# A change to a kernel

A Trainium2 kernel in Tile for eight cores. Each change is traced through the code before it is run; then its result is given, and at the end why.

## The inputs

From the reference program:

~~~python
D_MODEL = 1024
BATCH = 1
SEQ = 512
DEPTH = 2
CHUNK = 64
Q_BLOCK = 128
N_MIXERS = 3
D_FF = 2816
EPS = 1e-6
A_HEADS = 8
A_KV_HEADS = 2
A_GROUP = A_HEADS // A_KV_HEADS
A_HEAD_DIM = 128
IDX_HEADS = 8
IDX_DIM = 64
TOPK_MAX = 256
A_SIZES = (A_HEADS * A_HEAD_DIM, A_KV_HEADS * A_HEAD_DIM, A_KV_HEADS * A_HEAD_DIM, IDX_HEADS * IDX_DIM, IDX_DIM, IDX_HEADS)
B_HEADS = 8
B_HEAD_DIM = 128
B_SIZES = (B_HEADS * B_HEAD_DIM, B_HEADS * B_HEAD_DIM, B_HEADS * B_HEAD_DIM, B_HEADS, B_HEADS * B_HEAD_DIM)
C_HEADS = 4
C_KEY_DIM = D_MODEL // 2
C_VAL_DIM = D_MODEL
C_HK = C_KEY_DIM // C_HEADS
C_HV = C_VAL_DIM // C_HEADS
C_GATE_RANK = 16
C_GATE_TAU = 16.0
C_SIZES = (C_KEY_DIM, C_KEY_DIM, C_VAL_DIM, C_VAL_DIM, C_GATE_RANK)
N_A = len(range(0, DEPTH, N_MIXERS))
N_B = len(range(1, DEPTH, N_MIXERS))
N_C = len(range(2, DEPTH, N_MIXERS))
kernel_name = "hybrid_dsa_fox_gla_macaron_adaln"
_drawn_inputs = setup_float32
def setup_float32(seed: int = 0) -> dict:
    key = jax.random.key(0)
    ks = jax.random.split(key, 24)
    nrm = lambda k, shape, s: jax.random.normal(k, shape, jnp.float32) * s
    D = D_MODEL
    return {
        "x": nrm(ks[0], (BATCH, SEQ, D), 1.0),
        "c": nrm(ks[1], (BATCH, D), 1.0),
        "mod_w": nrm(ks[2], (DEPTH, D, 9 * D), 0.5 * D ** -0.5),
        "mod_b": nrm(ks[3], (DEPTH, 9 * D), 0.02),
        "ffn1_w_gu": nrm(ks[4], (DEPTH, D, 2 * D_FF), D ** -0.5),
        "ffn1_w_down": nrm(ks[5], (DEPTH, D_FF, D), D_FF ** -0.5),
        "ffn2_w_gu": nrm(ks[6], (DEPTH, D, 2 * D_FF), D ** -0.5),
        "ffn2_w_down": nrm(ks[7], (DEPTH, D_FF, D), D_FF ** -0.5),
        "post_gain": 1.0 + nrm(ks[8], (DEPTH, D), 0.02),
        "dsa_w_in": nrm(ks[9], (N_A, D, sum(A_SIZES)), D ** -0.5),
        "dsa_q_gain": 1.0 + nrm(ks[10], (N_A, A_HEAD_DIM), 0.02),
        "dsa_k_gain": 1.0 + nrm(ks[11], (N_A, A_HEAD_DIM), 0.02),
        "dsa_w_out": nrm(ks[12], (N_A, A_HEADS * A_HEAD_DIM, D), (A_HEADS * A_HEAD_DIM) ** -0.5),
        "fox_w_in": nrm(ks[13], (N_B, D, sum(B_SIZES)), D ** -0.5),
        "fox_f_bias": jax.random.uniform(ks[14], (N_B, B_HEADS), jnp.float32, 1.0, 4.0),
        "fox_q_gain": 1.0 + nrm(ks[15], (N_B, B_HEAD_DIM), 0.02),
        "fox_k_gain": 1.0 + nrm(ks[16], (N_B, B_HEAD_DIM), 0.02),
        "fox_w_out": nrm(ks[17], (N_B, B_HEADS * B_HEAD_DIM, D), (B_HEADS * B_HEAD_DIM) ** -0.5),
        "gla_w_in": nrm(ks[18], (N_C, D, sum(C_SIZES)), D ** -0.5),
        "gla_w_gate_up": nrm(ks[19], (N_C, C_GATE_RANK, C_KEY_DIM), C_GATE_RANK ** -0.5),
        "gla_b_gate": nrm(ks[20], (N_C, C_KEY_DIM), 0.1),
        "gla_o_gain": 1.0 + nrm(ks[21], (N_C, C_HV), 0.02),
        "gla_w_out": nrm(ks[22], (N_C, C_VAL_DIM, D), C_VAL_DIM ** -0.5),
    }
def setup_float32(seed=0):
    import zlib
    import numpy as np
    out = dict(_drawn_inputs(seed))
    spreads = {}
    factors = {'dsa_q_gain': 8.0, 'dsa_k_gain': 8.0, 'fox_q_gain': 21.596, 'fox_k_gain': 8.0}
    for name, (base, spread) in spreads.items():
        noise = np.random.default_rng([zlib.crc32(name.encode()), seed]).standard_normal(out[name].shape)
        drawn = base * np.exp(spread * noise) if base else spread * noise
        out[name] = __import__('jax').numpy.asarray(drawn.astype(out[name].dtype))
    for name, factor in factors.items():
        out[name] = (out[name] * factor).astype(out[name].dtype)
    return out
def setup_inputs():
    return {k: jnp.asarray(v).astype(jnp.bfloat16) for k, v in setup_float32(0).items()}
~~~

## The kernel

This version passes the check below. Parts that the changes do not touch are left out, as marked.

~~~python
import numpy as np
import ml_dtypes
import concourse.bass as bass
from concourse import mybir
AX = ("core_a", "core_b", "hbm")
RG = [list(range(8))]
F32 = mybir.dt.float32
F16 = mybir.dt.float16
BF = mybir.dt.bfloat16
ACT = mybir.ActivationFunctionType
ALU = mybir.AluOpType
AXX = mybir.AxisListType.X
EPS = 1e-6
NEG = -1e30
L_A2A = 2.8
L_AG = 2.5
L_KK = 2.0
HOP = 0.13
FILL = 0.6
def input_shard_spec():
    return {
        "ffn1_w_down": (None, AX, None),
        "ffn2_w_down": (None, AX, None),
    }
def tile_of(x):
    return x.tensor.name if hasattr(x, "tensor") else None
def size_of(ap):
    m = 1
    for d in ap.shape[1:]:
        m *= d
    return m
class Clocked:
    log = []
    def __init__(self, engine, kind):
        self.engine, self.kind = engine, kind
    def __getattr__(self, name):
        f = getattr(self.engine, name)
        def call(out, *args, **kw):
# ... lines 39 to 53 left out
            r = [x for x in map(tile_of, args + tuple(v for k, v in kw.items() if k != "accum_out")) if x]
            Clocked.log.append((self.kind, t, w, r))
            return f(out, *args, **kw)
        return call
class At:
    def __init__(self, t):
        self.t = t
POLL = object()
BULK = object()
def kernel(tc, ins, outs):
    nc = tc.nc
# ... lines 65 to 87 left out
    same = (row[:, None] == row[None, :]).astype(np.float32)
# ... lines 89 to 93 left out
    with tc.sbuf_pool(name="wt", bufs=1) as wt, \
# ... lines 95 to 97 left out
        epsc = st.tile([128, 1], F32, name="epsc")
        nc.vector.memset(epsc[:], EPS)
        rows = st.tile([32, 128], BF, name="rows")
        nc.vector.memset(rows[:], 0.0)
        nc.scalar.dma_start(out=rows[0:8, :], in_=ins["c"][0].rearrange("(k p) -> k p", p=128))
        ident_b = st.tile([128, 128], BF, name="ident_b")
# ... lines 104 to 107 left out
        xr = wt.tile([64, 1024], BF, name="xr", tag="wo1")
        chain = []
        def load(dst, src, free=False, **kw):
            d = nc.sync.dma_start(out=dst, in_=src, **kw)
            if not free:
                if len(chain) >= 2:
                    tc.add_manual_dep(d.ins, chain[-2].ins.name,
                                      mybir.DependencyInfo(mybir.DependencyClass.Sync, mybir.DependencyReason.DATA),
                                      reason="bounded loads in flight")
                chain.append(d)
        mod_groups = [(0, 0, 3), (0, 24, 6), (1, 0, 9)]
        mod_t, mod_b = [], []
        def mod_load(gi):
            layer, t0, T = mod_groups[gi]
            t = wt.tile([128, 8, T * 128], BF, name=f"modw{gi}", tag=("sh8", "sh12", "sh18")[gi])
            src = ins["mod_w"][layer].rearrange("(k p) f -> p k f", p=128)
            n = (1, 4, 8)[gi]
            for i in range(n):
                ks = slice(8 // n * i, 8 // n * (i + 1))
                load(t[:, ks], src[:, ks, bass.ds(pid * (T * 128) + t0 * 128, T * 128)], free=gi == 0)
            b = st.tile([1, T * 128], BF, name=f"modb{gi}")
            load(b[:], ins["mod_b"][layer:layer + 1, bass.ds(pid * (T * 128) + t0 * 128, T * 128)], free=gi == 0)
            mod_t.append(t)
            mod_b.append(b)
        ffn_w = {}
        def ffn_load(layer, which):
            g = wt.tile([128, 8, 352], BF, name=f"wg{layer}{which}", tag="wg", bufs=2)
            u = wt.tile([128, 8, 352], BF, name=f"wu{layer}{which}", tag="wu", bufs=2)
            d = wt.tile([128, 3, 1024], BF, name=f"wd{layer}{which}", tag="wd", bufs=2)
            src = ins[f"ffn{which}_w_gu"][layer].rearrange("(k p) f -> p k f", p=128)
            for t, o in ((g, 0), (u, 2816)):
                for k in (0, 4):
                    load(t[:, k:k + 4], src[:, k:k + 4, bass.ds(pid * 352 + o, 352)])
            sd = ins[f"ffn{which}_w_down"][layer]
            load(d[:, 0:2, :], sd[0:256, :].rearrange("(k p) d -> p k d", p=128))
            load(d[:96, 2, :], sd[256:352, :])
            ffn_w[(layer, which)] = (g, u, d)
# ... lines 145 to 149 left out
        widx = wt.tile([128, 8, 584], BF, name="widx")
        wiw = st.tile([128, 8, 8], BF, name="wiw")
        for i in range(2):
            load(widx[:, 4 * i:4 * i + 4], din[:, 4 * i:4 * i + 4, 1536:2120])
        wdup = wt.tile([128, 8, 9, 2, 64], BF, name="wdup", tag="sh18")
        mod_load(1)
        am_b = st.tile([128, 2, 128], BF, name="am_b")
        load(am_b[:], c_am[bass.ds(pid * 128, 128), :].rearrange("p (h n) -> p h n", h=2))
        fc_f = st.tile([128, 292], F32, name="fc_f")
        load(fc_f[:], c_fc[:, :])
        ii_f = fc_f[:, 0:32]
        wqkv = wt.tile([128, 3, 8, 128], BF, name="wqkv", tag="sh8")
# ... lines 162 to 165 left out
        ee_b = st.tile([128, 4, 224], BF, name="ee_b")
        load(ee_b[:], c_ee[:, :].rearrange("p (q n) -> p q n", q=4))
        wo0 = wt.tile([128, 1, 1024], BF, name="wo0")
# ... lines 169 to 171 left out
        ident = st.tile([128, 128], F16, name="ident")
        nc.vector.tensor_copy(ident[:], ident_b[:])
        ones_d = st.tile([128, 128], BF, name="ones_d")
        nc.vector.memset(ones_d[:], 1.0 / 1024)
        ones_h = st.tile([128, 128], BF, name="ones_h")
        nc.vector.memset(ones_h[:], 1.0 / 128)
        ones_64 = st.tile([128, 128], F16, name="ones_64")
        nc.vector.memset(ones_64[:], 1.0 / 64)
        one2 = st.tile([1, 2], F16, name="one2")
        nc.vector.memset(one2[:], 0.0)
        nc.vector.memset(one2[:, 0:1], 1.0)
        one1 = st.tile([1, 1], F32, name="one1")
        nc.vector.memset(one1[:], 1.0)
        PB = {"a": 2, "b": 2}
        cur = [0]
        written, used, freed, rings = {}, {}, {}, {}
        def ring(t, tag, bufs):
            q = rings.setdefault(tag, [])
            name = tile_of(t[:])
            if len(q) >= bufs:
                freed[name] = used.get(q[-bufs], 0.0) + HOP
            q.append(name)
            return t
        def pt(shape, dt=F32, tag="a"):
            t = tag if tag == "b" else tag + str(cur[0])
            return ring(ps.tile(shape, dt, name="ps_" + t, tag=t, bufs=PB[tag]), t, PB[tag])
        oacc = ps.tile([128, 2, 256], F32, name="oacc", bufs=1)
        idle = ps.tile([128, 512], F32, name="idle", bufs=1)
        zeros = st.tile([128, 512], BF, name="zeros")
        nc.vector.memset(zeros[:], 0.0)
        PE, DV, AC = Clocked(nc.tensor, "pe"), Clocked(nc.vector, "dve"), Clocked(nc.scalar, "act")
        def own(shape, dt, name, bufs=1):
            return ring(wk.tile(shape, dt, name=name + str(cur[0]), bufs=bufs), name + str(cur[0]), bufs)
        tri_b = cm_b = wf = wff = fb = wo1 = None
        def late_loads_fn():
            nonlocal tri_b, cm_b, wf, wff, fb, wo1
            tri_b = st.tile([128, 384], BF, name="tri_b")
            load(tri_b[:], c_tri[:, :])
            cm_b = st.tile([128, 128], BF, name="cm_b")
            load(cm_b[:], c_cm[:, :])
            fin = ins["fox_w_in"][0].rearrange("(k p) f -> p k f", p=128)
            wf = wt.tile([128, 4, 8, 128], BF, name="wf", tag="sh8")
            for i, o in enumerate((2048, 1024, 0, 3080)):
                load(wf[:, i], fin[:, :, bass.ds(pid * 128 + o, 128)])
            wff = st.tile([128, 8], BF, name="wff")
            load(wff[:].unsqueeze(2), fin[:, :, bass.ds(pid + 3072, 1)], allow_slow_non_contiguous=True)
            fb = st.tile([128, 1], BF, name="fb")
            load(fb[:], ins["fox_f_bias"][0:1, bass.ds(pid, 1)].to_broadcast([128, 1]))
            wo1 = wt.tile([128, 1, 1024], BF, name="wo1", tag="wo1")
            load(wo1[:, 0], ins["fox_w_out"][0][bass.ds(pid * 128, 128), :])
            ffn_load(1, 2)
        cps = pt([128, 8], BF, "b")
        PE.transpose(cps[:], rows[0:8], ident_b[0:8, 0:8])
        ccol = st.tile([128, 8], F32, name="ccol")
        DV.tensor_copy(ccol[:], cps[:])
        condf = st.tile([128, 8], F32, name="condf")
# ... lines 228 to 232 left out
        cond = st.tile([128, 8, 2], F16, name="cond")
        DV.tensor_copy(cond[:, :, 0], condf[:])
        DV.tensor_tensor(cond[:, :, 1], condf[:], cond[:, :, 0], ALU.subtract)
        xs = [st.tile([128, 8, 32], F32, name=f"xs{h}") for h in range(2)]
# ... lines 237 to 239 left out
        for h in range(2):
            DV.tensor_copy(xs[h][:], xps[:, :, 32 * h:32 * h + 32])
        def allgather(dst, src, stream=None):
            with tc.collective(replica_groups=RG, shared_outs=[dst], sems=1, stream=stream) as cc:
                n = cc.remote_dma_broadcast_einops(dst, src, remote_sem=cc.sems[0], repeat="R p f -> S p R f")
                cc.wait_inc(cc.sems[0], n, acquire=[dst])
        def alltoall(dst, src, stream=None):
            with tc.collective(replica_groups=RG, shared_outs=[dst], sems=1, stream=stream) as cc:
                n = cc.remote_dma_broadcast_einops(dst, src, remote_sem=cc.sems[0], rearrange="R p S f -> S p R f")
                cc.wait_inc(cc.sems[0], n, acquire=[dst])
        mods = [[st.tile([128, 8], F32, name=f"mods{l}{j}") for j in range(9)] for l in range(2)]
        def mod_compute(gi):
            layer, t0, T = mod_groups[gi]
            p = pt([128, T, 2], F32, "b")
            for t in range(T):
                for k in range(8):
                    PE.matmul(p[:, t, :], mod_t[gi][:, k, 128 * t:128 * t + 128], cond[:, k, :],
                                     start=(k == 0), stop=False)
                PE.matmul(p[:, t, :], mod_b[gi][:, 128 * t:128 * t + 128], one2[:], start=False, stop=True)
            yield 0.0
            psb = wk.tile([128, T, 2], F32, name="modsb")
            DV.tensor_copy(psb[:], p[:])
            o = wk.tile([128, T], F32, name=f"modo{gi}", bufs=1)
            DV.tensor_tensor(o[:], psb[:, :, 0], psb[:, :, 1], ALU.add)
            g = st.tile([128, 8, T], F32, name=f"modg{gi}")
            allgather(g[:], o[:], "m")
            return g
        def mod_finish(gi, g):
            layer, t0, T = mod_groups[gi]
            gf = g[:].rearrange("p r t -> p (r t)")
            for j in range(t0 // 8, (t0 + 8 * T) // 8):
                s = gf[:, 8 * j - t0:8 * j - t0 + 8]
                m = mods[layer][j]
                if j in (1, 4, 7):
                    DV.tensor_scalar(m[:], s, 1.0, None, ALU.add)
                elif j in (2, 8):
                    DV.tensor_scalar(m[:], s, 0.5, None, ALU.mult)
                else:
                    DV.tensor_copy(m[:], s)
        def mcol(layer, j, dt):
            return mods[layer][j][:, dt:dt + 1]
        def mvec(layer, j):
            return mods[layer][j][:].unsqueeze(2).to_broadcast([128, 8, 32])
        def rstd(src):
            sq = own([128, 8, 32], BF, name="sq")
            AC.activation(sq[:], src, ACT.Square)
            yield 0.0
            ms = pt([128, 32], F32, "b")
            for dt in range(8):
                PE.matmul(ms[:], ones_d[:], sq[:, dt, :], start=(dt == 0), stop=(dt == 7))
            yield 0.0
            r = own([128, 32], F32, name="rstd")
            rq = wk.tile([128, 32], F32, name="rq")
            AC.activation(rq[:], ms[:], ACT.Ln, bias=epsc[:])
            AC.activation(r[:], rq[:], ACT.Exp, scale=-0.5)
            yield 0.0
            return r
        def bc_r(r):
            return r[:].unsqueeze(1).to_broadcast([128, 8, 32])
        def norm_mod(layer, j, h, split=False):
            t = own([128, 8, 32], F32, name="nt")
            DV.tensor_tensor(t[:], xs[h][:], mvec(layer, j + 1), ALU.mult)
            yield None
            r = yield from rstd(xs[h][:])
            t2 = wk.tile([128, 8, 32], F32, name="nt2")
            DV.tensor_tensor(t2[:], t[:], bc_r(r), ALU.mult)
            hown = own([128, 8, 32], F16, name="hown")
            lo = None
            if not split:
                DV.tensor_tensor(hown[:], t2[:], mvec(layer, j), ALU.add)
            else:
                hf = wk.tile([128, 8, 32], F32, name="hf", bufs=1)
                lo = own([128, 8, 32], F16, name="hlo")
                DV.tensor_tensor(hf[:], t2[:], mvec(layer, j), ALU.add)
                DV.tensor_copy(hown[:], hf[:])
                DV.tensor_tensor(lo[:], hf[:], hown[:], ALU.subtract)
            G = own([128, 8, 256], F16, name="G", bufs=2)
            allgather(G[:], hown[:].rearrange("p a b -> p (a b)"), h)
            return G, hown, lo
        def gview(G, dt):
            return G[:].rearrange("p r (a b) -> p r a b", a=8)[:, :, dt, :]
        def rb(ap):
            return ap.rearrange("p (r b) -> p r b", r=8)
        def logistic(dst, src):
            AC.activation(dst, src, ACT.Exp, scale=-1.0)
            AC.activation(dst, dst, ACT.Ln, bias=1.0)
            AC.activation(dst, dst, ACT.Exp, scale=-1.0)
        def down_rs(layer, j_gate, h, d, rhs):
            send = own([128, 8, 8, 32], F16, name="send")
            def evac(pair, p):
                for q in range(2):
                    dt = 2 * pair + q
                    dst = send[:, :, dt, :]
                    src = p[:, q].rearrange("p (s b) -> p s b", s=8)
                    if q == 0:
                        AC.activation(dst, src, ACT.Copy, scale=mcol(layer, j_gate, dt))
                    else:
                        DV.tensor_scalar(dst, src, mcol(layer, j_gate, dt), None, ALU.mult)
            last = None
            for pair in range(4):
                yield BULK
                p = pt([128, 2, 256], F32, "a")
                for q in range(2):
                    dt = 2 * pair + q
                    for ft, (a, m) in enumerate(rhs):
                        PE.matmul(p[:, q], d[:m, ft, 128 * dt:128 * dt + 128], a,
                                  start=(ft == 0), stop=(ft == len(rhs) - 1))
                end = yield None
                if last:
                    yield At(last[2])
                    evac(*last[:2])
                    yield None
                last = (pair, p, end)
            yield At(last[2])
            evac(*last[:2])
            recv = own([128, 8, 256], F16, name="recv")
            alltoall(recv[:], send[:].rearrange("p s a b -> p s (a b)"), h)
            yield L_A2A
            acc = pt([128, 256], F32, "b")
            for r in range(8):
                PE.matmul(acc[:], ident[:], recv[:, r, :], start=(r == 0), stop=(r == 7))
            yield 0.0
            xv = xs[h][:].rearrange("p a b -> p (a b)")
            DV.tensor_tensor(xv, xv, acc[:], ALU.add)
            yield 0.0
        def ffn(layer, which, h, G, j_gate):
            g, u, d = ffn_w[(layer, which)]
            rhs = []
            def gate(p, aT, m):
                gx = own([128, 256], F32, name="gx")
                DV.tensor_scalar(gx[:m], p[:m, 0, :], -40.0, None, ALU.max)
                w2 = own([128, 256], F32, name="gu")
                DV.tensor_tensor(w2[:m], gx[:m], p[:m, 1, :], ALU.mult)
                s = own([128, 256], F32, name="silu")
                logistic(s[:m], gx[:m])
                yield 0.0
                DV.tensor_tensor(aT[:m, :], w2[:m], s[:m], ALU.mult)
            last = None
            for ft in range(3):
                m = 128 if ft < 2 else 96
                yield BULK
                aT = own([128, 256], F16, name=f"aT{ft}_")
                p = pt([128, 2, 256], F32, "a")
                for w_i, w in enumerate((g, u)):
                    if w_i:
                        yield None
                        yield BULK
                    for k in range(8):
                        PE.matmul(rb(p[:m, w_i, :]), w[:, k, 128 * ft:128 * ft + m], gview(G, k),
                                  start=(k == 0), stop=(k == 7))
                end = yield None
                if last:
                    yield At(last[3])
                    yield from gate(*last[:3])
                    yield None
                last = (p, aT, m, end)
                rhs.append((aT[:m, :], m))
            yield At(last[3])
            yield from gate(*last[:3])
            yield 0.0
            yield from down_rs(layer, j_gate, h, d, rhs)
        def proj(w, G):
            p = pt([128, 256], F32, "a")
            for k in range(8):
                PE.matmul(rb(p[:]), w[:, k, :], gview(G, k), start=(k == 0), stop=(k == 7))
            return p
        def headnorm_a(p):
            sq = own([128, 256], BF, name="hsq", bufs=2)
            AC.activation(sq[:], p[:], ACT.Square)
            return sq
        def headnorm_b(p, sq, gain, o):
            ms = pt([128, 256], F32, "b")
            PE.matmul(ms[:], ones_h[:], sq[:], start=True, stop=True)
            yield 0.0
            r = own([128, 256], F32, name="hr")
            AC.activation(r[:], ms[:], ACT.Ln, bias=epsc[:])
            AC.activation(r[:], r[:], ACT.Exp, scale=-0.5)
            yield 0.0
            DV.scalar_tensor_tensor(o, p[:], gain, r[:], ALU.mult, ALU.mult)
        def qkv(wq, wk_, wv, G, h, gq, gk, qn, knv):
            yield BULK
            pq = proj(wq, G)
            end = yield None
            yield BULK
            pk = proj(wk_, G)
            endk = yield None
            yield At(end)
            sq = headnorm_a(pq)
            yield 0.0
            yield from headnorm_b(pq, sq, gq, qn)
            yield BULK
            pv = proj(wv, G)
            endv = yield None
            yield At(endk)
            sk = headnorm_a(pk)
            yield 0.0
            yield from headnorm_b(pk, sk, gk, knv)
            yield At(endv)
            vf = own([128, 256], F16, name="vf")
            DV.tensor_copy(vf[:], pv[:])
            yield 0.0
            vp = pt([128, 2, 128], F16, "b")
            for b in range(2):
                PE.transpose(vp[:, b, :], vf[:, 128 * b:128 * b + 128], ident[:])
            yield 0.0
            vT = st.tile([128, 2, 128], F16, name=f"vT{h}")
            DV.tensor_copy(vT[:], vp[:])
            yield 0.0
            return vT
        def softmax(i, S):
            n = 128 * (i + 1)
            nm = own([128, 1], F32, name="nm")
            DV.tensor_reduce(nm[:], S[:, 0:n], AXX, ALU.max, negate=True)
            yield 0.0
            P = own([128, 512], F16, name="P", bufs=2)
            sm = own([128, 1], F32, name="sm", bufs=2)
            AC.activation(P[:, 0:n], S[:, 0:n], ACT.Exp, bias=nm[:], accum_out=sm[:])
            return P, sm
        def pv_apply(i, P, sm, vTs, oT):
# ... lines 459 to 467 left out
            PT = own([128, 4, 128], F16, name="PT")
# ... lines 469 to 473 left out
        def attend(h, logits, vTs):
            oT = oacc[:, h]
            sms = []
            for b in range(2):
                S = pt([128, 512], F32, "a")
# ... lines 479 to 489 left out
        def dup_index_weights():
            for k in range(0, 8, 2):
                for cp in range(2):
                    DV.tensor_copy(wdup[:, k:k + 2, :, cp, :], widx[:, k:k + 2, 0:576].rearrange("p k (h d) -> p k h d", d=64))
                yield 0.3
            DV.tensor_copy(wiw[:], widx[:, :, 576:584])
        kn0 = st.tile([128, 512], F16, name="kn0")
        D = {"KK": {}, "vT": {}}
        def dsa(h):
# ... lines 499 to 517 left out
            KK = st.tile([128, 8, 64], F16, name=f"KK{h}")
            allgather(KK[:], kk[:].rearrange("p a b -> p (a b)"), ("k", h))
            def landed():
                yield 0.8 + L_KK
                D["KK"][h] = KK
            spawn(landed())
            yield None
            qp = pt([128, 8, 2, 32], F32, "a")
            for hd in range(8):
                if hd % 4 == 0:
                    yield BULK
                for k in range(8):
                    PE.matmul(qp[:, hd].rearrange("p a b -> p (a b)"), wdup[:, k, hd].rearrange("p a b -> p (a b)"), hl[:, k].rearrange("p a b -> p (a b)"), start=(k == 0), stop=(k == 7))
# ... lines 531 to 538 left out
                                         wiw[:, k].rearrange("p (g t) -> p g t", t=4)[:, :, q],
                                         start=(n == 0), stop=(n == 15))
                        n += 1
            M["index", h] = 1
            yield 0.0
            qf = own([128, 8, 32], F32, name="qf")
            AC.copy(qf[:], qp[:, :, 1, :])
            yield 0.0
            DV.tensor_tensor(qf[:], qf[:], qp[:, :, 0, :], ALU.add)
# ... lines 548 to 550 left out
            iw = own([128, 2], F32, name="iw")
            DV.tensor_scalar(iw[:], wps[:], 8 ** -0.5 * 64 ** -0.5, None, ALU.mult)
            yield 0.0
            while h not in D["KK"] or 0 not in D["KK"]:
                yield POLL
            sp = pt([128, 128], F32, "a")
            rls = []
            for g in range(2):
                dp = pt([128, 512], F32, "a")
                for kh in range(h + 1):
                    kview = D["KK"][kh][:].rearrange("p r (z b) -> p r z b", z=2)
# ... lines 562 to 580 left out
            qn = st.tile([128, 256], F16, name=f"qn{h}")
            def select():
# ... lines 583 to 627 left out
                e = yield None
                DV.tensor_tensor_scan(pre[:np_], eq[:np_], eq[:np_], 0.0, ALU.add, ALU.max)
                e2 = yield None
                yield At(max(e, e2))
                room = own([128, 1], F32, name="room")
                DV.tensor_scalar(room[:np_], bp[:np_], 128.5, None, ALU.add)
                yield 0.0
                DV.scalar_tensor_tensor(pre[:np_], pre[:np_], room[:np_], eq[:np_], ALU.is_le, ALU.mult)
                yield 0.0
                bias = own([128, 128], BF, name="tkbias")
                DV.scalar_tensor_tensor(bias[:np_], pre[:np_], -1.0, gt[:np_], ALU.add, ALU.add)
                MB = wk.tile([np_, 8, 128], BF, name=f"MB{h}", bufs=1)
                allgather(MB[:], bias[:np_], h)
                yield L_KK + 0.2 * h
                return MB
            def project():
                D["vT"][h] = yield from qkv(wqkv[:, 0], wqkv[:, 1], wqkv[:, 2], G, h, qgs[:, 0:1], cols[:, 25:26], qn[:],
                                            kn0[:, 256 * h:256 * h + 256])
            spawn(project())
            MB = yield from select()
            while h not in D["vT"] or 0 not in D["vT"]:
                yield POLL
            def logits(S, b, n):
                PE.matmul(S[:, 0:n], qn[:, 128 * b:128 * b + 128], kn0[:, 0:n], start=True, stop=False)
                for q in range(n // 128):
                    for j in range(4):
                        PE.matmul(S[:, 128 * q:128 * q + 128], ee_b[0:np_, q, 96 - 32 * j:224 - 32 * j], MB[:, 4 * b + j, :],
                                  start=False, stop=(q == n // 128 - 1 and j == 3))
# ... lines 656 to 660 left out
        kn1 = st.tile([128, 512], F16, name="kn1")
        ncum = st.tile([128, 512], F16, name="ncum")
        X = {"vT": {}, "nh": {}, "cum": {}}
        def fox(h):
            G, _, _ = yield from norm_mod(1, 3, h)
# ... lines 666 to 674 left out
            qn = st.tile([128, 256], F16, name=f"qn{h}")
            def forget():
                zt = pt([128, 2], F32, "b")
                for b in range(2):
                    PE.matmul(zt[:, b:b + 1], zr[:, 128 * b:128 * b + 128], one1[:], start=True, stop=True)
                yield 0.0
                z = own([128, 2], F32, name="fz")
                DV.tensor_tensor(z[:], zt[:], fb[:].to_broadcast([128, 2]), ALU.add)
                a = own([128, 2], F32, name="fa")
                DV.scalar_tensor_tensor(a[:], z[:], -1.0, z[:], ALU.mult, ALU.max)
                yield 0.0
                AC.activation(a[:], a[:], ACT.Exp, scale=-1.0)
                AC.activation(a[:], a[:], ACT.Ln, bias=1.0)
                DV.tensor_scalar(z[:], z[:], 0.0, None, ALU.min)
                yield 0.0
                nlf = own([128, 2], F32, name="nlf")
                DV.tensor_tensor(nlf[:], a[:], z[:], ALU.subtract)
                nh = st.tile([128, 2, 2], F16, name=f"nh{h}")
                DV.tensor_copy(nh[:, 0, :], nlf[:])
                DV.tensor_tensor(nh[:, 1, :], nlf[:], nh[:, 0, :], ALU.subtract)
                X["nh"][h] = nh
                yield 0.0
                while 0 not in X["nh"]:
                    yield POLL
                cp = pt([128, 256], F32, "b")
                terms = [(X["nh"][0], tt, slice(0, 256), slice(128, 384)) for tt in range(2)] if h else []
                terms += [(nh, 0, slice(0, 256), slice(0, 256)), (nh, 1, slice(128, 256), slice(0, 128))]
                for ti, (src, tt, oc, tcs) in enumerate(terms):
                    for s in range(2):
                        PE.matmul(cp[:, oc], src[:, s, tt:tt + 1].to_broadcast([128, 128]), tri_b[:, tcs],
                                         start=(ti == 0 and s == 0), stop=(ti == len(terms) - 1 and s == 1))
                yield 0.0
                nv = ncum[:, 256 * h:256 * h + 256]
                DV.tensor_copy(nv, cp[:])
                DV.tensor_tensor(nv[64:128], cp[64:128], nv[64:128], ALU.subtract)
                yield 0.0
                X["cum"][h] = 1
            spawn(forget())
            X["vT"][h] = yield from qkv(wf[:, 2], wf[:, 1], wf[:, 0], G, h, qgs[:, 1:2], cols[:, 27:28], qn[:],
                                        kn1[:, 256 * h:256 * h + 256])
            yield BULK
            pg = proj(wf[:, 3], G)
            yield 0.0
            sg = own([128, 256], F32, name="sg")
            DV.tensor_scalar(sg[:], pg[:], -40.0, None, ALU.max)
            yield 0.0
            logistic(sg[:], sg[:])
            yield None
            while 0 not in X["vT"] or h not in X["cum"]:
                yield POLL
            def logits(S, b, n):
                PE.matmul(S[:, 0:n], qn[:, 128 * b:128 * b + 128], kn1[:, 0:n], start=True, stop=False)
                PE.matmul(S[:, 0:n], ones_64[:], ncum[:, 0:n], start=False, stop=False)
                PE.matmul(S[:, n - 128:n], ident_b[:], cm_b[:], start=False, stop=True)
            oT = yield from attend(h, logits, X["vT"])
            o = own([128, 256], F16, name="o")
            DV.tensor_tensor(o[:], oT, sg[:], ALU.mult)
            yield 0.0
            yield from down_rs(1, 5, h, wo1, [(o[:], 128)])
        def post(layer, h):
            pg = cols[:, 8 + 8 * layer:16 + 8 * layer].unsqueeze(2).to_broadcast([128, 8, 32])
            t = own([128, 8, 32], F32, name="nt")
            DV.tensor_tensor(t[:], xs[h][:], pg, ALU.mult)
            r = yield from rstd(xs[h][:])
            dst = xs[h] if layer == 0 else own([128, 8, 32], BF, name="xb")
            DV.tensor_tensor(dst[:], t[:], bc_r(r), ALU.mult)
            yield 0.0
            return dst
        def final(h):
            xb = yield from post(1, h)
            op = pt([32, 8, 128], BF, "b")
            for dt in range(8):
                PE.transpose(op[:, dt, :], xb[:, dt], ident_b[:])
            yield 0.0
            ob = wk.tile([32, 1024], BF, name="ob", bufs=1)
            DV.tensor_copy(ob[:], op[:].rearrange("p a b -> p (a b)"))
            full = wt.tile([32, 8, 1024], BF, name="full", tag="sh18")
            allgather(full[:], ob[:], h)
            nc.sync.dma_start(out=out[0, 256 * h:256 * h + 256, :].rearrange("(r i) d -> i r d", r=8), in_=full[:])
            yield 0.0
        live = []
        free = {"pe": 0.0, "dve": 0.0, "act": 0.0}
        class Stream:
            def __init__(self, gen, h, ready):
                self.gen, self.h, self.ready, self.send, self.rank, self.bulk = gen, h, ready, None, len(order), False
                order.append(self)
        order = []
        active = [None]
        def spawn(gen):
            live.append(Stream(gen, cur[0], active[0].end))
        def advance(s):
            gap = s.ready - free["pe"]
            if gap > 0.5:
                for _ in range(min(int(gap * FILL / 0.22), 40)):
                    nc.tensor.matmul(idle[:], zeros[:, 0:128], zeros[:], start=True, stop=True)
                free["pe"] = s.ready
            cur[0] = s.h
            active[0] = s
            s.end = s.ready
            Clocked.log.clear()
            try:
                y = s.gen.send(s.send)
            except StopIteration:
                live.remove(s)
                y = None
            end, kind = s.ready, None
            for e, d, w, r in Clocked.log:
                t = max(free[e], s.ready) if kind is None else free[e]
                for x in r:
                    if x in written:
                        te, ke = written[x]
                        t = max(t, te + (0.0 if ke == e == "pe" else HOP))
                for x in w:
                    t = max(t, freed.get(x, 0.0))
                t += d
                free[e] = t
                for x in w:
                    written[x] = (t, e)
                for x in w + r:
                    used[x] = t
                end = max(end, t)
                kind = e
            t = end
            s.send = s.end = t
            s.bulk = y is BULK
            if y is POLL:
                s.ready = t + 0.2
            elif isinstance(y, At):
                s.ready = max(s.ready, y.t)
            elif y is not None and y is not BULK:
                s.ready = t + (HOP if kind else 0.0) + y
        def drive(gen):
            while True:
                try:
                    next(gen)
                except StopIteration as e:
                    return e.value
        def run():
            while live:
                advance(min(live, key=lambda s: (max(s.ready, free["pe"] if s.bulk else 0.0), s.rank)))
        M = {}
        def mod_stream():
            yield 4.0
            yield from dup_index_weights()
            yield At(12.5)
            g = yield from mod_compute(1)
            yield L_KK
            mod_finish(1, g)
            M[1] = 1
            while ("index", 0) not in M or ("index", 1) not in M:
                yield POLL
            mod_load(2)
            yield 18.0
            g = yield from mod_compute(2)
            yield L_KK
            mod_finish(2, g)
            M[2] = 1
            while ("mixed", 1) not in M:
                yield POLL
            late_loads_fn()
        def stream(h):
            yield from ffn(0, 1, h, first[h], 2)
            while 1 not in M:
                yield POLL
            yield from dsa(h)
            M["mixed", h] = 1
            G, _, _ = yield from norm_mod(0, 6, h)
            yield L_AG
            yield from ffn(0, 2, h, G, 8)
            yield from post(0, h)
            while 2 not in M:
                yield POLL
            G, _, _ = yield from norm_mod(1, 0, h)
            yield L_AG
            yield from ffn(1, 1, h, G, 2)
            yield from fox(h)
            G, _, _ = yield from norm_mod(1, 6, h)
            yield L_AG
            yield from ffn(1, 2, h, G, 8)
            yield from final(h)
        ET = mybir.EngineType
        with tc.manual_schedule(engines={ET.PE, ET.DVE, ET.Activation}):
            first = []
            for h in range(2):
# ... lines 859 to 862 left out
                G = own([128, 8, 256], F16, name="G", bufs=2)
# ... lines 864 to 876 left out
            cols = st.tile([128, 32], F32, name="cols")
            DV.tensor_copy(cols[:], cps2[:])
            qgs = st.tile([128, 2], F32, name="qgs")
            DV.tensor_scalar(qgs[:, 0:1], cols[:, 24:25], 128 ** -0.5, None, ALU.mult)
            DV.tensor_scalar(qgs[:, 1:2], cols[:, 26:27], 128 ** -0.5, None, ALU.mult)
            free.update(pe=0.0, dve=0.0, act=0.0)
            for h, gen in enumerate((stream(0), stream(1), mod_stream())):
                live.append(Stream(gen, min(h, 1), 0.0))
            run()
~~~

## The check

Each version is built for the chip and then run in the instruction-level simulator with its race detector on. The run must end, and the outputs must be finite and agree with the reference within bounds. A version can fail by a data race, a semaphore race, a deadlock, NaN or inf, wrong values, a read of memory that it has not written, or a refusal by the build. The simulator fills memory that was never written with NaN and refuses most reads of bytes that still belong to an earlier tile. Tile gives a tile its slot at its first write; tiles of one tag take their slots in the order in which the code first writes them, while other ready work may be reordered; a deadlock over slots is found when the kernel is built.

## Change 1, to the kernel above

~~~diff
--- before.py
+++ after.py
@@ -56,9 +56,11 @@
             return f(out, *args, **kw)
         return call
 class At:
-    def __init__(self, t):
+    def __init__(self, *t):
         self.t = t
-POLL = object()
+class Wait:
+    def __init__(self, *keys):
+        self.keys = keys
 BULK = object()
 def kernel(tc, ins, outs):
     nc = tc.nc
@@ -289,7 +291,7 @@
                 PE.matmul(ms[:], ones_d[:], sq[:, dt, :], start=(dt == 0), stop=(dt == 7))
             yield 0.0
             r = own([128, 32], F32, name="rstd")
-            rq = wk.tile([128, 32], F32, name="rq")
+            rq = own([128, 32], F32, name="rq")
             AC.activation(rq[:], ms[:], ACT.Ln, bias=epsc[:])
             AC.activation(r[:], rq[:], ACT.Exp, scale=-0.5)
             yield 0.0
@@ -301,14 +303,14 @@
             DV.tensor_tensor(t[:], xs[h][:], mvec(layer, j + 1), ALU.mult)
             yield None
             r = yield from rstd(xs[h][:])
-            t2 = wk.tile([128, 8, 32], F32, name="nt2")
+            t2 = own([128, 8, 32], F32, name="nt2")
             DV.tensor_tensor(t2[:], t[:], bc_r(r), ALU.mult)
             hown = own([128, 8, 32], F16, name="hown")
             lo = None
             if not split:
                 DV.tensor_tensor(hown[:], t2[:], mvec(layer, j), ALU.add)
             else:
-                hf = wk.tile([128, 8, 32], F32, name="hf", bufs=1)
+                hf = own([128, 8, 32], F32, name="nt2")
                 lo = own([128, 8, 32], F16, name="hlo")
                 DV.tensor_tensor(hf[:], t2[:], mvec(layer, j), ALU.add)
                 DV.tensor_copy(hown[:], hf[:])
@@ -520,6 +522,7 @@
             def landed():
                 yield 0.8 + L_KK
                 D["KK"][h] = KK
+                flag("KK", h)
             spawn(landed())
             yield None
             qp = pt([128, 8, 2, 32], F32, "a")
@@ -539,7 +542,7 @@
                                          wiw[:, k].rearrange("p (g t) -> p g t", t=4)[:, :, q],
                                          start=(n == 0), stop=(n == 15))
                         n += 1
-            M["index", h] = 1
+            flag("index", h)
             yield 0.0
             qf = own([128, 8, 32], F32, name="qf")
             AC.copy(qf[:], qp[:, :, 1, :])
@@ -551,8 +554,7 @@
             iw = own([128, 2], F32, name="iw")
             DV.tensor_scalar(iw[:], wps[:], 8 ** -0.5 * 64 ** -0.5, None, ALU.mult)
             yield 0.0
-            while h not in D["KK"] or 0 not in D["KK"]:
-                yield POLL
+            yield Wait(("KK", h), ("KK", 0))
             sp = pt([128, 128], F32, "a")
             rls = []
             for g in range(2):
@@ -628,7 +630,7 @@
                 e = yield None
                 DV.tensor_tensor_scan(pre[:np_], eq[:np_], eq[:np_], 0.0, ALU.add, ALU.max)
                 e2 = yield None
-                yield At(max(e, e2))
+                yield At(e, e2)
                 room = own([128, 1], F32, name="room")
                 DV.tensor_scalar(room[:np_], bp[:np_], 128.5, None, ALU.add)
                 yield 0.0
@@ -643,10 +645,10 @@
             def project():
                 D["vT"][h] = yield from qkv(wqkv[:, 0], wqkv[:, 1], wqkv[:, 2], G, h, qgs[:, 0:1], cols[:, 25:26], qn[:],
                                             kn0[:, 256 * h:256 * h + 256])
+                flag("vT", h)
             spawn(project())
             MB = yield from select()
-            while h not in D["vT"] or 0 not in D["vT"]:
-                yield POLL
+            yield Wait(("vT", h), ("vT", 0))
             def logits(S, b, n):
                 PE.matmul(S[:, 0:n], qn[:, 128 * b:128 * b + 128], kn0[:, 0:n], start=True, stop=False)
                 for q in range(n // 128):
@@ -693,9 +695,9 @@
                 DV.tensor_copy(nh[:, 0, :], nlf[:])
                 DV.tensor_tensor(nh[:, 1, :], nlf[:], nh[:, 0, :], ALU.subtract)
                 X["nh"][h] = nh
-                yield 0.0
-                while 0 not in X["nh"]:
-                    yield POLL
+                flag("nh", h)
+                yield 0.0
+                yield Wait(("nh", 0))
                 cp = pt([128, 256], F32, "b")
                 terms = [(X["nh"][0], tt, slice(0, 256), slice(128, 384)) for tt in range(2)] if h else []
                 terms += [(nh, 0, slice(0, 256), slice(0, 256)), (nh, 1, slice(128, 256), slice(0, 128))]
@@ -708,10 +710,11 @@
                 DV.tensor_copy(nv, cp[:])
                 DV.tensor_tensor(nv[64:128], cp[64:128], nv[64:128], ALU.subtract)
                 yield 0.0
-                X["cum"][h] = 1
+                flag("cum", h)
             spawn(forget())
             X["vT"][h] = yield from qkv(wf[:, 2], wf[:, 1], wf[:, 0], G, h, qgs[:, 1:2], cols[:, 27:28], qn[:],
                                         kn1[:, 256 * h:256 * h + 256])
+            flag("fvT", h)
             yield BULK
             pg = proj(wf[:, 3], G)
             yield 0.0
@@ -720,8 +723,7 @@
             yield 0.0
             logistic(sg[:], sg[:])
             yield None
-            while 0 not in X["vT"] or h not in X["cum"]:
-                yield POLL
+            yield Wait(("fvT", 0), ("cum", h))
             def logits(S, b, n):
                 PE.matmul(S[:, 0:n], qn[:, 128 * b:128 * b + 128], kn1[:, 0:n], start=True, stop=False)
                 PE.matmul(S[:, 0:n], ones_64[:], ncum[:, 0:n], start=False, stop=False)
@@ -731,17 +733,54 @@
             DV.tensor_tensor(o[:], oT, sg[:], ALU.mult)
             yield 0.0
             yield from down_rs(1, 5, h, wo1, [(o[:], 128)])
-        def post(layer, h):
-            pg = cols[:, 8 + 8 * layer:16 + 8 * layer].unsqueeze(2).to_broadcast([128, 8, 32])
+        def post_gain(layer):
+            return cols[:, 8 + 8 * layer:16 + 8 * layer].unsqueeze(2).to_broadcast([128, 8, 32])
+        def post_norm(h):
+            x1 = own([128, 8, 32], F32, name="nt")
+            DV.tensor_tensor(x1[:], xs[h][:], post_gain(0), ALU.mult)
+            sq = own([128, 8, 32], BF, name="sq")
+            AC.activation(sq[:], xs[h][:], ACT.Square)
+            yield 0.0
+            sg = own([128, 8, 32], BF, name="sqg")
+            AC.activation(sg[:], x1[:], ACT.Square)
+            yield 0.0
+            ms = pt([128, 2, 32], F32, "b")
+            for i, q in enumerate((sq, sg)):
+                for dt in range(8):
+                    PE.matmul(ms[:, i, :], ones_d[:], q[:, dt, :], start=(dt == 0), stop=(dt == 7))
+            e1 = yield None
+            t2 = own([128, 8, 32], F32, name="nt2")
+            DV.tensor_tensor(t2[:], x1[:], mvec(1, 1), ALU.mult)
+            yield At(e1)
+            ln = own([128, 32], F32, name="pnl")
+            r1 = own([128, 32], F32, name="rstd")
+            r1s = own([128, 32], F32, name="pns")
+            AC.activation(ln[:], ms[:, 0, :], ACT.Ln, bias=epsc[:])
+            AC.activation(r1s[:], ln[:], ACT.Exp, scale=-1.0)
+            AC.activation(r1[:], ln[:], ACT.Exp, scale=-0.5)
+            yield 0.0
+            v = own([128, 32], F32, name="pnv")
+            DV.tensor_tensor(v[:], ms[:, 1, :], r1s[:], ALU.mult)
+            yield 0.0
+            AC.activation(v[:], v[:], ACT.Ln, bias=epsc[:])
+            AC.activation(v[:], v[:], ACT.Exp, scale=-0.5)
+            e2 = yield None
+            DV.tensor_tensor(xs[h][:], x1[:], bc_r(r1), ALU.mult)
+            yield At(e2)
+            DV.tensor_tensor(v[:], v[:], r1[:], ALU.mult)
+            DV.tensor_tensor(t2[:], t2[:], bc_r(v), ALU.mult)
+            hown = own([128, 8, 32], F16, name="hown")
+            DV.tensor_tensor(hown[:], t2[:], mvec(1, 0), ALU.add)
+            G = own([128, 8, 256], F16, name="G", bufs=2)
+            allgather(G[:], hown[:].rearrange("p a b -> p (a b)"), h)
+            return G
+        def final(h):
             t = own([128, 8, 32], F32, name="nt")
-            DV.tensor_tensor(t[:], xs[h][:], pg, ALU.mult)
+            DV.tensor_tensor(t[:], xs[h][:], post_gain(1), ALU.mult)
             r = yield from rstd(xs[h][:])
-            dst = xs[h] if layer == 0 else own([128, 8, 32], BF, name="xb")
-            DV.tensor_tensor(dst[:], t[:], bc_r(r), ALU.mult)
-            yield 0.0
-            return dst
-        def final(h):
-            xb = yield from post(1, h)
+            xb = own([128, 8, 32], BF, name="xb")
+            DV.tensor_tensor(xb[:], t[:], bc_r(r), ALU.mult)
+            yield 0.0
             op = pt([32, 8, 128], BF, "b")
             for dt in range(8):
                 PE.transpose(op[:, dt, :], xb[:, dt], ident_b[:])
@@ -755,14 +794,19 @@
         live = []
         free = {"pe": 0.0, "dve": 0.0, "act": 0.0}
         class Stream:
-            def __init__(self, gen, h, ready):
-                self.gen, self.h, self.ready, self.send, self.rank, self.bulk = gen, h, ready, None, len(order), False
-                order.append(self)
-        order = []
-        active = [None]
+            def __init__(self, gen, h, ready, name):
+                self.gen, self.h, self.ready, self.name = gen, h, ready, name
+                self.send, self.bulk, self.wait, self.kids = None, False, (), 0
+        raised, active = {}, [None]
+        flags_now = []
+        def flag(*key):
+            flags_now.append(key)
         def spawn(gen):
-            live.append(Stream(gen, cur[0], active[0].end))
+            p = active[0]
+            live.append(Stream(gen, cur[0], p.ready, p.name + "abcd"[p.kids]))
+            p.kids += 1
         def advance(s):
+            s.ready = max([s.ready] + [raised[k] for k in s.wait])
             gap = s.ready - free["pe"]
             if gap > 0.5:
                 for _ in range(min(int(gap * FILL / 0.22), 40)):
@@ -770,38 +814,42 @@
                 free["pe"] = s.ready
             cur[0] = s.h
             active[0] = s
-            s.end = s.ready
+            before = len(live)
             Clocked.log.clear()
+            flags_now.clear()
             try:
                 y = s.gen.send(s.send)
             except StopIteration:
                 live.remove(s)
+                before -= 1
                 y = None
-            end, kind = s.ready, None
+            t, kind = s.ready, None
             for e, d, w, r in Clocked.log:
-                t = max(free[e], s.ready) if kind is None else free[e]
+                b = max(free[e], s.ready) if kind is None else free[e]
                 for x in r:
                     if x in written:
                         te, ke = written[x]
-                        t = max(t, te + (0.0 if ke == e == "pe" else HOP))
+                        b = max(b, te + (0.0 if ke == e == "pe" else HOP))
                 for x in w:
-                    t = max(t, freed.get(x, 0.0))
-                t += d
-                free[e] = t
+                    b = max(b, freed.get(x, 0.0))
+                b += d
+                free[e] = b
                 for x in w:
-                    written[x] = (t, e)
+                    written[x] = (b, e)
                 for x in w + r:
-                    used[x] = t
-                end = max(end, t)
+                    used[x] = b
+                t = max(t, b)
                 kind = e
-            t = end
-            s.send = s.end = t
+            for k in flags_now:
+                raised[k] = t
+            for c in live[before:]:
+                c.ready = t
+            s.send = t
             s.bulk = y is BULK
-            if y is POLL:
-                s.ready = t + 0.2
-            elif isinstance(y, At):
-                s.ready = max(s.ready, y.t)
-            elif y is not None and y is not BULK:
+            s.wait = y.keys if isinstance(y, Wait) else ()
+            if isinstance(y, At):
+                s.ready = max(s.ready, *y.t)
+            elif isinstance(y, float):
                 s.ready = t + (HOP if kind else 0.0) + y
         def drive(gen):
             while True:
@@ -811,40 +859,35 @@
                     return e.value
         def run():
             while live:
-                advance(min(live, key=lambda s: (max(s.ready, free["pe"] if s.bulk else 0.0), s.rank)))
-        M = {}
+                c = [s for s in live if all(k in raised for k in s.wait)]
+                advance(min(c, key=lambda s: (max([s.ready, free["pe"] if s.bulk else 0.0] + [raised[k] for k in s.wait]), s.name)))
         def mod_stream():
             yield 4.0
             yield from dup_index_weights()
-            yield At(12.5)
+            yield 5.0
             g = yield from mod_compute(1)
             yield L_KK
             mod_finish(1, g)
-            M[1] = 1
-            while ("index", 0) not in M or ("index", 1) not in M:
-                yield POLL
+            flag("mod", 1)
+            yield Wait(("index", 0), ("index", 1))
             mod_load(2)
             yield 18.0
             g = yield from mod_compute(2)
             yield L_KK
             mod_finish(2, g)
-            M[2] = 1
-            while ("mixed", 1) not in M:
-                yield POLL
+            flag("mod", 2)
+            yield Wait(("mixed", 1))
             late_loads_fn()
         def stream(h):
             yield from ffn(0, 1, h, first[h], 2)
-            while 1 not in M:
-                yield POLL
+            yield Wait(("mod", 1))
             yield from dsa(h)
-            M["mixed", h] = 1
+            flag("mixed", h)
             G, _, _ = yield from norm_mod(0, 6, h)
             yield L_AG
             yield from ffn(0, 2, h, G, 8)
-            yield from post(0, h)
-            while 2 not in M:
-                yield POLL
-            G, _, _ = yield from norm_mod(1, 0, h)
+            yield Wait(("mod", 2))
+            G = yield from post_norm(h)
             yield L_AG
             yield from ffn(1, 1, h, G, 2)
             yield from fox(h)
@@ -881,5 +924,5 @@
             DV.tensor_scalar(qgs[:, 1:2], cols[:, 26:27], 128 ** -0.5, None, ALU.mult)
             free.update(pe=0.0, dve=0.0, act=0.0)
             for h, gen in enumerate((stream(0), stream(1), mod_stream())):
-                live.append(Stream(gen, min(h, 1), 0.0))
+                live.append(Stream(gen, min(h, 1), 0.0, str(h)))
             run()
~~~

### Trace

1. The diff, hunk by hunk.
 - `At` takes several times; `POLL` is replaced by `Wait(*keys)`.
 - `rstd`: `rq` moves from `wk.tile` to `own`, tag `rq0`/`rq1`, [128,32] F32.
 - `norm_mod`: `t2` becomes `own(..., name="nt2")`; in the split branch `hf` becomes `own(..., name="nt2")` too.
 - `dsa`: flags `KK`, `index`, `vT`; poll loops become `Wait`; `At(e, e2)`.
 - `fox`: flags `nh`, `cum`, `fvT`; poll loops become `Wait`.
 - `post` is split into `post_gain`, `post_norm` (layer 0 fused with the next norm) and `final`. New tags are `sqg`, `pnl`, `pns`, `pnv`; new PSUM tile `ms` [128,2,32].
 - `Stream`, `spawn`, `advance`, `run`: names, `raised`, `flags_now`. `mod_stream` and `stream` use flags; `At(12.5)` becomes `yield 5.0`.

2. `At` and the yields. `s.ready = max(s.ready, *y.t)` unpacks one or two times, so `At(last[2])`, `At(e1)` and `At(e, e2)` all work. Other yields are tested by `isinstance(y, float)`. The printed values are 0.0, 0.3, 4.0, 5.0, 18.0, `L_A2A`, `L_AG`, `L_KK`, `L_KK + 0.2 * h` and `0.8 + L_KK`, all floats. Yields in the omitted parts of `select`, `pv_apply` and `attend` cannot be checked.

3. `rq`. Its writer is `AC.activation(rq[:], ms[:], ACT.Ln, ...)` and its reader is the next activation, writing `r` under tag `rstd`. The two tags differ. The next `rq` of the same half is written in a later `rstd`, after that reader in program order. One slot is enough.

4. `norm_mod` without split. `t` has tag `nt0` for h=0 and `t2` has tag `nt20`; these strings are different. `t2` is written from `t` and then read by `DV.tensor_tensor(hown[:], t2[:], mvec(layer, j), ALU.add)`, whose output has tag `hown0`. The slot of `t2` is released after that read, and the next `nt20` writer comes later. This branch is sound.

5. `norm_mod` with split. The new code is:
 `t2 = own([128, 8, 32], F32, name="nt2")`
 `hf = own([128, 8, 32], F32, name="nt2")`
 `DV.tensor_tensor(hf[:], t2[:], mvec(layer, j), ALU.add)`.
 Do the two tiles share a slot? `own` calls `wk.tile(shape, dt, name=name + str(cur[0]), bufs=bufs)` with `bufs=1`. No tag is passed, and inside `own` there is no variable per tile, so the name is what tells rings apart. The kernel's own bookkeeping says the same: `ring(..., name + str(cur[0]), bufs)`. Between the two calls there is no yield, so `cur[0]` is unchanged and both are `nt20` (or both `nt21`). One tag has one slot of 8*32*4 = 1024 bytes per partition.

6. Slots by hand for h=0. First `DV.tensor_tensor(t2[:], t[:], bc_r(r), ALU.mult)` is the first write of `t2`, which takes the sole slot. `hf` gets its slot at its first write, the add in step 5. That slot is free only once `t2` is released, and a tile's release depends on all its accessors. The last accessor of `t2` is that same add, which reads `t2[:]`. So the add needs a slot that becomes free only after the add has run.

7. Could another line break the circle? In the version before, `t2` came from `wk.tile(name="nt2")` and `hf` from `wk.tile(name="hf", bufs=1)`, so their slots were separate. In the new text the element-for-element in-place form would be safe on one tile, yet here there are two tile objects. The allocator sees a new tile of the tag whose predecessor still has a reader. `manual_schedule` lists DVE among its engines, and no other instruction releases `t2`. The circle stays closed.

8. Is the split branch reached? `dsa` uses `hl[:, k]` as a moving operand in `PE.matmul(qp[:, hd]..., hl[:, k]...)`. Its assignment is in omitted lines 499 to 517. The only printed producer of a low part of `norm_mod`'s output is `lo`, which is None unless `split` is true, and `fox` discards that value with `G, _, _`. The `hl` in `dsa` therefore points firmly to a split call, though the call line itself is not shown. Each half runs `dsa` once, and the first half to arrive meets the circle.

9. `post_norm` operands. `ms` takes 2*32*4 = 256 bytes in one bank. Group i=0 runs eight matmuls to `stop`, and only then does group i=1 start. By the Trainium skill's page "PSUM — Partial Sum Buffer", a starting matmul clears only written bits over the bank, not data, so the finished columns 0..31 survive for the ACT reads. The DVE multiply of `v` takes one PSUM input, `ms[:, 1, :]`, and one SBUF input, which is legal.

10. `post_norm` arithmetic. `r1s` = exp(-ln) = r1 squared, so `v` becomes rsqrt(mean((x·gain)²)·r1² + eps), the norm of the post-normed row. Then `t2` = x·gain·(1+scale)·v·r1 plus the shift gives the next norm's output. `xs[h]` is overwritten after its reads by the first multiply and the Square, which Tile orders. `mvec(1, 1)` is written by `mod_finish(2, g)`, ahead of `flag("mod", 2)`, on which the stream waits. Its single `nt2` tile is read and written in place as one tile, unlike step 5.

11. The scheduler's flags. `mod 1` depends on nothing from the streams; `index` follows it in each; `mod 2` follows both; `mixed 1` comes after `index 1`. `KK 0`, `vT 0`, `nh 0` and `fvT 0` are raised by half 0 without waiting on half 1. So the printed keys leave `c` nonempty. In `spawn`, `"abcd"[p.kids]` has four letters; the printed spawns of a stream are `landed`, `project` and `forget`, three. Omitted spawns cannot be counted. `before -= 1` on StopIteration keeps `live[before:]` pointing at new children.

12. Weighing. The rewritten flag machinery and the fused post-norm hold in the printed lines, and the added space is a few small tiles. The fault of steps 5 to 8 lies on a fixed program order, independent of any timing: `hf` waits for the slot of `t2`, whose release waits for the instruction that first writes `hf`. The forecast is a slot deadlock found while the kernel is built, before any simulated output exists.

Verdict before the run: it deadlocks (chance of passing: 4 in 100).

### Result

The version deadlocked.

~~~text
concourse.bass_interp.DeadlockException: Deadlock detected!
Tile nt20_712 (needed by I-714, InstTensorTensor from kernel.py::56) is waiting for a slot of tag 'nt20' (without tag= or offset=, a tile's tag is its name) of pool 'wk' (bufs=1); all of that tag's slots are held by nt20_709.
Tile modw2_1087 (needed by I-1088, InstDMACopy from kernel.py::113) is waiting for a slot of tag 'sh18' of pool 'wt' (bufs=1); all of that tag's slots are held by wdup_141.
If the tiles on a line above must be live at the same time, raise bufs= for their tag or give some of them another tag.
Core 0, ins I-715, InstTensorCopy from kernel.py::56 deadlocked waiting for instruction I-714, InstTensorTensor from kernel.py::56 to complete in instruction I-715
Core 0, ins I-716, InstTensorTensor from kernel.py::56 deadlocked waiting for instruction I-715, InstTensorCopy from kernel.py::56 to complete in instruction I-716
Core 0, ins I-720, InstRemoteDMABroadcastHostgenTriggerAnt from kernel.py::246 deadlocked waiting for instruction I-715, InstTensorCopy from kernel.py::56 to complete in instruction I-720
Core 0, ins I-721, InstRemoteWaitInc from kernel.py::247 deadlocked waiting for instruction I-720, InstRemoteDMABroadcastHostgenTriggerAnt from kernel.py::246 to complete in instruction I-721
Core 0, ins I-732, InstMatmult from kernels/tile_own_a7
~~~

## Trying a fix

Steps 5 and 6 found it: `hf` is nt20_712, first written by I-714, and `t2` is nt20_709, holder of the only nt20 slot. The modw2_1087 line likely follows, through wdup_141's stalled readers. Adding in place in `t2`, as `post_norm` multiplies in place, needs no second tile.

~~~diff
--- before.py
+++ after.py
@@ -311,9 +311,8 @@
                 DV.tensor_tensor(hown[:], t2[:], mvec(layer, j), ALU.add)
             else:
-                hf = own([128, 8, 32], F32, name="nt2")
                 lo = own([128, 8, 32], F16, name="hlo")
-                DV.tensor_tensor(hf[:], t2[:], mvec(layer, j), ALU.add)
-                DV.tensor_copy(hown[:], hf[:])
-                DV.tensor_tensor(lo[:], hf[:], hown[:], ALU.subtract)
+                DV.tensor_tensor(t2[:], t2[:], mvec(layer, j), ALU.add)
+                DV.tensor_copy(hown[:], t2[:])
+                DV.tensor_tensor(lo[:], t2[:], hown[:], ALU.subtract)
             G = own([128, 8, 256], F16, name="G", bufs=2)
             allgather(G[:], hown[:].rearrange("p a b -> p (a b)"), h)
~~~

One `t2` tile now carries the product and the sum over identical elements, so no slot waits for its own reader, and both halves are cured. No space is added. The remaining risk is hidden behind the build failure: the new order of instructions under `manual_schedule`, and `ms` of `post_norm` holding one of the two shared "b" slots across several yields. The printed keys and arithmetic hold, so a pass is likely. Chance of passing: 85 in 100.

The patched version passed the check.

The pass confirms that adding in place breaks the slot circle and that no second fault stops this check; the patched version was not run on a chip. The patch cures the fault: the second tile is gone and no order is added. The link drawn from `wdup` to the `modw2` line rests on left-out lines, hence its "likely". No other printed place needs the same mend.

## Why change 1 failed

A tile gets its slot at its first write and gives it back only after its last accessor; with `bufs=1`, one instruction cannot be both for two tiles of one tag. The slot rule in the check's text and the tag rule in the message, a tile's name when none is given, decide it. Before the change, `t2` and `hf` had separate names, "nt2" and "hf", and so separate slots.

On a chip. The build stops while the instructions are being ordered, so no program exists and nothing reaches a chip.

The trace in hindsight. Right outcome by the right cause; steps 5 and 6 decided it.

Step 11 is false in part: `nh 0` and `fvT 0` are not raised "without waiting on half 1". `stream` yields `Wait(("mod", 2))` before `fox`, and `mod_stream` raises that flag only after `Wait(("index", 0), ("index", 1))`, so half 1 must raise `index 1` first. No circle follows, since `index 1` needs no later flag of half 0.

Step 8 inferred a split call that stands in left-out lines; the message bears it out, as only the split branch makes two `nt2` tiles in a row. The pass of the patched version settles, for this check, the doubts about the omitted yields and spawns and about `post_norm`.

To carry over. When a change puts more tiles under one tag, check whether the instruction that first writes a tile also accesses the tile whose slot it must take (with `bufs=1`, the one before it), or must run before some access to that tile. Either way it waits for a slot that cannot come free, even where, as here, in-place use of a single tile would be sound.
